# A change to a kernel

A Trainium2 kernel in raw Bass. Each change is traced through the code before it is run; then its result is given, and at the end why.

## The inputs

From the reference program:

~~~python
D_MODEL = 1024
BATCH = 1
SEQ = 1024
DEPTH = 1
N_HEADS = 8
HEAD_DIM = 64
ATT_WIDTH = N_HEADS * HEAD_DIM
PATTERNS = ((128, 1), (512, 4), (2048, 16))
SSM_GROUPS = 16
SSM_GROUP_CH = 16
SSM_WIDTH = SSM_GROUPS * SSM_GROUP_CH
SSM_STATE = 64
D_FF = 2048
CONV_W = 3
IN_WIDTH = 3 * ATT_WIDTH + SSM_WIDTH + 2 * D_MODEL
EPS = 1e-6
NEG_INF = -1e30
CHUNK = 128
A_GROUPS = 8
A_WIDTH = 512
A_HEAD = A_WIDTH // A_GROUPS
B_WIDTH = 512
CONV_WIDTH = 3
C_WIDTH = 512
POOL_WINDOWS = (2, 4, 8, 16)
C_GROUP = C_WIDTH // len(POOL_WINDOWS)
IN_TOTAL = 3 * A_WIDTH + 4 * B_WIDTH + 2 * C_WIDTH + 3 * D_MODEL
RMS_EPS = 1e-6
LN_EPS = 1e-5
_first_inputs = second_inputs
_narrow_inputs = second_inputs
_drawn_inputs = setup_inputs
def setup_inputs(seed=0):
    out = dict(first_inputs(seed))
    for name, value in second_inputs(seed + 1).items():
        if name != "x":
            out[name + "_2"] = value
    return out
def setup_inputs(seed=0):
    import zlib
    import numpy as np
    out = dict(_drawn_inputs(seed))
    spreads = {}
    factors = {'g_mix': 8.0,
     'b_gate': 8.0,
     'a_re': 64.0,
     'a_im': 46.8,
     'log_dt': 55.544,
     'b_re': 64.0,
     'b_im': 57.88,
     'c_re': 64.0,
     'c_im': 58.752,
     'b_glu': 8.0,
     'g_ffn': 5.034,
     'b_conv': 7.328}
    for name, (base, spread) in spreads.items():
        noise = np.random.default_rng([zlib.crc32(name.encode()), seed]).standard_normal(out[name].shape)
        drawn = base * np.exp(spread * noise) if base else spread * noise
        out[name] = __import__('jax').numpy.asarray(drawn.astype(out[name].dtype))
    for name, factor in factors.items():
        out[name] = (out[name] * factor).astype(out[name].dtype)
    return out
~~~

## The kernel

This version passes the check below. Parts that the changes do not touch are left out, as marked.

~~~python
from contextlib import ExitStack, contextmanager
import numpy as np
import concourse.bass as bass
from concourse import mybir
ACT = mybir.ActivationFunctionType
ALU = mybir.AluOpType
F32 = mybir.dt.float32
F32R = mybir.dt.float32r
P = 128
T = 1024
D = 1024
KD = D // P
HALF = 512
NB = 256
HEADS, HD = 8, 64
# ... lines 16 to 28 left out
QB = T // P
# ... lines 30 to 35 left out
N_V2, N_A, N_GA, N_B, N_GB, N_C, N_GC, N_WO, N_END = 55, 57, 61, 69, 77, 85, 89, 97, 101
# ... lines 37 to 42 left out
def units_before(n):
    return 2 * n if n <= N_PROJ else 30 + 4 * (n - N_PROJ) if n <= N_OUT else 2 * n + 8
# ... lines 45 to 47 left out
def places(rows):
    at, out = 0, {}
    for name, n in rows.items():
        out[name] = at
        at += n
    return out, at
# ... lines 54 to 59 stand in the diff
class Steps:
    def __init__(self, eng, sem):
        self.eng, self.sem, self.base, self.n = eng, sem, 0, 0
    def __call__(self, ins):
        ins.then_inc(self.sem, 1)
        self.n += 1
        self.eng.wait_ge(self.sem, self.base + self.n)
    @contextmanager
    def loop(self, trips, per):
        start = self.base + self.n
        with self.eng.Fori(0, trips) as i:
# ... lines 71 to 74 left out
def constants():
# ... lines 76 to 82 left out
    bias = np.float32(delta)[None] * slopes[:, None, None] + np.float32(log8)[None]
    inv = np.stack([1.0 / np.minimum(np.arange(1, 17), w) for w in WINDOWS])
    return dict(
        k_ident=np.eye(P, dtype=np.float32),
        k_bias=np.ascontiguousarray(bias, np.float32),
        k_inv=np.ascontiguousarray(np.broadcast_to(inv[None], (P, 4, 16)), np.float32),
    )
def build(nc, a, out):
    ctx = ExitStack()
    with ctx:
        base = -(-nc.sbuf_base // 32) * 32
        kib = 1024
        def at(name, shape, offset, dt=F32):
            return nc.alloc_sbuf_tensor_at(name, shape, dt, offset=base + offset)
        fence = ctx.enter_context(nc.sbuf_tensor("fence", [P, (nc.sbuf_top - base) // 4], F32))
        act_h = at("act_h", [P, KD, T], 0, F32R)
        act_l = at("act_l", [P, KD, T], 32 * kib, F32R)
        w_h = at("w_h", [P, 2, KD, NB], 64 * kib, F32R)
        w_l = at("w_l", [P, 2, KD, NB], 80 * kib, F32R)
        in2_h = at("in2_h", [P, 4, T], 96 * kib, F32R)
        in2_l = at("in2_l", [P, 4, T], 112 * kib, F32R)
        raw = at("raw", [P, 2, KD, NB], 128 * kib)
# ... lines 105 to 111 left out
        ident = keep("ident", [P, P])
# ... lines 113 to 116 left out
        eps_rms = keep("eps_rms", [P, 1])
# ... lines 118 to 138 left out
        bn = keep("bn", [P, QB, 6])
        bn_mv = keep("bn_mv", [P, QB, 2])
        ln_rstd = keep("ln_rstd", [P, QB])
        assert spot[0] <= 160 * kib, spot[0] / kib
        x_tok = at("x_tok", [P, QB, D], 96 * kib)
# ... lines 144 to 148 left out
        ada_w = at("ada_w", [P, N_ADA_EARLY, KD, NB], 0)
        sq = at("sq", [P, 2, T], 192 * kib)
        diag = at("diag", [P, QB, P], 192 * kib)
        diag_a = at("diag_a", [P, 2, QB // 2, P], 120 * kib)
        diag_b = at("diag_b", [P, 2, QB // 2, P], 200 * kib)
        acc = at("acc", [P, T], 203 * kib)
        acc2 = at("acc2", [P, 2, T], 56 * kib)
        stat = at("stat", [P, 6, QB], 207 * kib)
# ... lines 157 to 178 left out
        v_st = at("v_st", [P, 2, QB, P], 120 * kib)
        bias = at("bias", [P, 2, T], 146 * kib + 512)
        ada_lo = at("ada_lo", [P, KD // 2, NB], 154 * kib + 512)
        ada_hi = at("ada_hi", [P, KD // 2, NB], 200 * kib)
# ... lines 183 to 187 left out
        ada_part = at("ada_part", [P, 2, NB], 182 * kib)
        o_tok = at("o_tok", [P, QB, ATT], 184 * kib)
# ... lines 190 to 204 left out
        vg = at("vg", [P, QB, W2], 160 * kib)
        a_u = at("a_u", [P, 2, T], 176 * kib)
        a_z = at("a_z", [P, 2, T], 184 * kib)
        a_s = at("a_s", [P, T], 192 * kib)
        merged = at("merged", [P, KD, T], 160 * kib)
        br = at("br", [P, 2, T], 192 * kib)
        br2 = at("br2", [P, T], 200 * kib)
        pool_in = [br[:, 1, :], br2[:]]
# ... lines 213 to 220 stand in the diff
        STAGED = 5
        def prob_of(t):
            return (prob_short if t % 2 else prob_long)[:, t // 2 % 2, :]
        def prob_t_of(t):
            return pt_short if t % 2 else pt_long
        ps = ctx.enter_context(nc.psum_tensor("ps", [P, 4, T], F32))
# ... lines 227 to 230 left out
        v_d = nc.dram_tensor("v_scratch", [QB, P, ATT], F32).ap()
# ... lines 232 to 236 left out
        names = """vec_in const_in late_in g_row_in dve act colt colt_read c_ready consts_ready tr
# ... lines 238 to 243 left out
            pool_done cz_read cp_ready ch_ready sa_ready pa_read sb_ready pb_read mb_ready sc_ready pc_read
            mc_ready m2_high m2_ready s5_in mod2_ready passed
            ln_var ln_std ch_done y_ready otr2 ostd orow""".split()
# ... lines 247 to 252 left out
        h_back, x2_back, row_out = pair("h_back"), pair("x2_back"), pair("row_out")
        x_in, dt_in = pair("x_in", QB // 2), ctx.enter_context(nc.semaphore("dt_in"))
# ... lines 255 to 258 left out
        def col_a(name, j=0, n=1):
            return cols_a[:, at_a[name] + j:at_a[name] + j + n]
        def col_b(name, j=0, n=1):
            return cols_b[:, at_b[name] + j:at_b[name] + j + n]
        def weights(name, col, n=NB, row=0, k=KD):
            w = a[name][0]
# ... lines 265 to 270 stand in the diff
            sp.dma_start(ident[:], a["k_ident"]).then_inc(s["const_in"], 16)
            for t in range(0, QB, 2):
                sp.dma_start(x_tok[:, t:t + 2, :], a["x"][0].rearrange("(t p) d -> p t d", p=P)[:, t:t + 2, :])\
                  .then_inc(x_in[t // 2], 16)
            for t, rr in enumerate((ROWS_A, ROWS_B)):
                for name, r0 in places(rr)[0].items():
# ... lines 277 to 281 left out
            def ada_pair(i):
                for b in (2 * i, 2 * i + 1):
                    sp.dma_start(ada_w[:, b, :, :], weights("w_ada", bass.ds(b * NB, NB))).then_inc(ada0_in[i], 16)
            def first(k, col):
                sp.dma_start(raw[:, k, :, :], weights("w_in", bass.ds(col, NB))).then_inc(w_in_[k], 16)
# ... lines 287 to 291 left out
            sp.wait_ge(s["h_ready"], QB)
            sp.dma_start(h_d.rearrange("c p t -> p c t"), h_t[:]).then_inc(s["h_out"], 16)
            for m, name in enumerate(("b_re", "b_im")):
                sp.dma_start(b_in[:, m], a[name][0].rearrange("(t g) n c -> (g n) t c", g=2)).then_inc(s["s5_in"], 16)
            for m, name in enumerate(("c_re", "c_im")):
# ... lines 297 to 302 left out
            def load(n, k, name, col, row=0, kc=KD):
                sp.wait_ge(s["w_split"], n - 1)
                sp.sem_inc(s["passed"], 1)
                sp.dma_start(raw[:, k, 0:kc, :],
                             weights(name, bass.ds(col, NB), row=row, k=kc)).then_inc(w_in_[k], 16)
            def load_qkv(m):
                load(N_QKV + m, (N_QKV + m) % 2, "w_in", m * NB)
            def load_gate(m):
                load(N_GATE + m, (N_GATE + m) % 2, "w_in", 3 * ATT + SSM + m * NB)
# ... lines 312 to 352 left out
            def head(h):
                e, row = h % 2, slice(HD * (h % 2), HD * (h % 2) + HD)
                for half in range(2):
                    dst = slice(HD * half, HD * half + HD)
                    sp.dma_start(q2[dst, e, :].bitcast(F32), qk_d[h // 2, row, :]).then_inc(head_in[e], 16)
                    sp.dma_start(k_ll[dst, e, :].bitcast(F32), qk_d[KA + h // 2, row, :]).then_inc(head_in[e], 16)
            def head_bias(h):
                sp.dma_start(bias[:, h % 2, :], a["k_bias"][h]).then_inc(bias_in[h % 2], 16)
# ... lines 361 to 363 left out
            def ada(b, half):
                sp.dma_start((ada_hi if half else ada_lo)[:],
                             weights("w_ada", bass.ds((N_ADA_EARLY + b) * NB, NB), row=half * D // 2, k=KD // 2))\
                  .then_inc(ada_in[half], 16)
            def proj(j):
# ... lines 369 to 371 left out
                sp.dma_start(raw[:, n % 2, 0:KA, :],
                             weights("w_proj_att", bass.ds(j * NB, NB), k=KA)).then_inc(w_in_[n % 2], 16)
                sp.dma_start(raw[:, n % 2, KA:KA + 2, :],
                             weights("w_proj_ssm", bass.ds(j * NB, NB), k=2)).then_inc(ws_in[n % 2], 16)
# ... lines 376 to 446 left out
            load(N_OUT + 1, 0, "w_out", NB)
            sp.wait_ge(s["h_out"], 16)
            sp.wait_ge(s["gemm"], units_before(N_OUT))
# ... lines 450 to 453 left out
            for k in range(2):
                load(N_OUT + 2 + k, 1 - k, "w_out", (2 + k) * NB)
            with sp.Fori(0, 4) as q:
                for p in range(2):
                    for k in range(2):
                        load(8 * q + N_FFN + 2 * p + k, 1 - k, "w_up", q * 512 + (k * FF + p * NB))
                for p in range(2):
                    for k in range(2):
# ... lines 462 to 465 left out
                        sp.dma_start(raw[:, 1 - k, 0:4, :],
                                     wd[:, bass.ds(q * 4, 4), (2 * p + k) * NB:(2 * p + k + 1) * NB])\
# ... lines 468 to 481 left out
            def gate2(n0, g, name):
                with sp.Fori(0, 4) as j:
                    load(2 * j + n0, 1, "w_in_2", j * NB + (GATE2 + g * D))
                    load(2 * j + n0 + 1, 0, name, j * NB, kc=K2)
            pair2(N_V2, IN2["v"] * W2, IN2["v"] * W2 + NB)
            for p in range(2):
                pair2(N_A + 2 * p, IN2["u"] * W2 + p * NB, IN2["za"] * W2 + p * NB)
# ... lines 489 to 493 left out
            for p in range(2):
                pair2(N_B + 4 * p, IN2["xb"] * W2 + p * NB, IN2["cg"] * W2 + p * NB)
                pair2(N_B + 4 * p + 2, IN2["bg"] * W2 + p * NB, IN2["zb"] * W2 + p * NB)
            gate2(N_GB, 1, "w_pb_2")
            for p in range(2):
                pair2(N_C + 2 * p, IN2["xc"] * W2 + p * NB, IN2["zc"] * W2 + p * NB)
            gate2(N_GC, 2, "w_pc_2")
            pair_wo = [(N_WO, 1), (N_WO + 1, 0)]
            for n, k in pair_wo:
                load(n, k, "w_o_2", (n - N_WO) * NB)
            sp.wait_ge(s["m2_ready"], KD)
            for half in range(2):
                sp.dma_start(y_t[:, 4 * half:4 * half + 4, :], x2_d[4 * half:4 * half + 4].rearrange("c p t -> p c t"))\
                  .then_inc(x2_back[half], 16)
            sp.dma_start(g_row[:], a["final_g_2"].partition_broadcast(P)).then_inc(s["g_row_in"], 16)
# ... lines 509 to 515 stand in the diff
        @block.gpsimd
        def _(pool):
            nc.gpsimd.memset(ones[:], 1.0).then_inc(s["consts_ready"], 1)
            nc.gpsimd.memset(eps_rms[:], RMS_EPS).then_inc(s["consts_ready"], 1)
            nc.gpsimd.memset(eps_sq[:], RMS_EPS * RMS_EPS).then_inc(s["consts_ready"], 1)
            def split(n, k, landed, before=None, kc=KD, landed_ssm=None):
# ... lines 522 to 528 left out
                for half, done in enumerate((s["w_half"], s["w_split"])):
                    c = slice(half * kc // 2, (half + 1) * kc // 2)
                    nc.gpsimd.tensor_scalar(w_h[:, k, c, :], src[:, c, :], 1.0, None, ALU.mult).then_inc(s["w_high"], 1)
                    pool.wait_ge(s["w_high"], 2 * n + half + 1)
                    nc.gpsimd.tensor_tensor(w_l[:, k, c, :], src[:, c, :],
                                            w_h[:, k, c, :].bitcast(F32), ALU.subtract).then_inc(done, 1)
            def single(n, kc=KD, landed_ssm=None):
                split(n, n % 2, 16 * (n // 2 + 1), units_before(n - 1) if n >= 2 else None, kc, landed_ssm)
            def pairs(n0, trips, kcs=(KD, KD)):
                m = len(kcs)
                with pool.Fori(0, trips) as i:
                    for k, kc in enumerate(kcs):
                        n = n0 + k
                        split(i * m + n, n % 2, i * (8 * m) + 16 * (n // 2 + 1),
                              i * (2 * m) + units_before(n - 1), kc)
            stage_step = Steps(pool, s["staged"])
            def stage(h):
                e = h % 2
                own, other = slice(0, HD), slice(HD, P)
# ... lines 548 to 574 left out
            split(N_A, N_A % 2, 16 * (N_A // 2 + 1), units_before(N_V2) + 3)
# ... lines 576 to 586 left out
            pairs(N_WO, 2)
        @block.tensor
        def _(pe):
            def product_half(dst, k, cg, kc, high, low, th, kw=0, rest=None, each=None, base=0, after={}):
                tok = slice(HALF * th, HALF * th + HALF)
                for c in range(kc):
                    if rest is not None and c == kc // 2:
                        split_done(rest)
                    if each is not None:
                        pe.wait_ge(each, base + c + 1)
                    for p, (w, x) in enumerate(((w_h, high), (w_h, low), (w_l, high))):
# ... lines 598 to 602 left out
            def product(dst, k, cg, kc, high, low, kw=0, rest=None, each=None):
                for th in range(2):
                    last = product_half(dst, k, cg, kc, high, low, th, kw, None if th else rest, None if th else each)
                return last
            def product_pair(slots, k, kc, high, low, ready, base=0, split=None):
                for c in range(kc):
                    if split is not None and c == 0:
                        pe.wait_ge(s["w_half"], split + 1)
                    if split is not None and c == kc // 2:
                        split_done(split)
                    pe.wait_ge(ready, base + (c + 1))
                    for cg in range(2):
                        for th in range(2):
                            tok = slice(HALF * th, HALF * th + HALF)
                            for p, (w, x) in enumerate(((w_h, high), (w_h, low), (w_l, high))):
                                last = nc.tensor.matmul(slot(slots[cg])[:, tok], w[:, k, c, P * cg:P * cg + P], x[:, c, tok],
                                                        start=(c == 0 and p == 0), stop=(c == kc - 1 and p == 2),
                                                        skip_group_check=True)
                        if c == kc - 1:
                            last.then_inc(s["gemm"], 1)
            def rows_chunk(dst, k, t0, t, c):
                tok = slice((t0 + t) * P, (t0 + t + 1) * P)
                for p, (w, x) in enumerate(((w_h, act_h), (w_h, act_l), (w_l, act_h))):
                    last = nc.tensor.matmul(dst[:, NB * t:NB * t + NB], x[:, c, tok], w[:, k, c, :],
# ... lines 627 to 634 left out
            def split_done(n):
                pe.wait_ge(s["w_split"], n + 1)
            def qkv_unit(j):
# ... lines 638 to 640 left out
                elif j % 2 == 0:
                    split_done(n)
                for th in range(2):
                    pe.wait_ge(s["qkv_read"], AHEAD + (2 * j + th - 1 if j else 0))
                    if j < 2 * KA:
                        last = product_half(slot(0), n % 2, j % 2, KD, act_h, act_l, th, rest=None if j or th else n)
# ... lines 647 to 725 left out
            pe.wait_ge(s["h_ready"], QB)
            nc.tensor.transpose(slot(3)[:, 0:P], rows[:, 0, :], ident[:])
            nc.tensor.transpose(slot(3)[:, P:P + n_b], rows[0:n_b, 1, :], ident[0:n_b, 0:n_b]).then_inc(s["colt"], 1)
# ... lines 729 to 881 left out
            for j in range(KA):
                split_done(N_PROJ + j)
                for cg in range(2):
# ... lines 885 to 888 left out
                    product(slot(2 * cg + 1), (N_PROJ + j) % 2, cg, 2, ys_h, ys_l, kw=KA).then_inc(s["gemm"], 1)
                    first = s["ot_ready"] if j == 0 and cg == 0 else None
                    product(slot(2 * cg), (N_PROJ + j) % 2, cg, KA, o_h, o_l, each=first).then_inc(s["gemm"], 1)
# ... lines 892 to 896 left out
            for cg in range(2):
                product(slot(2 + cg), 0, cg, KD, act_h, act_l).then_inc(s["gemm"], 1)
# ... lines 899 to 910 left out
            def up_first(i, off):
# ... lines 912 to 918 left out
                for cg in range(2):
                    product(slot(2 + cg), 0, cg, KD, act_h, act_l).then_inc(s["gemm"], 1)
            def up_second(i, off):
                def at_q(m, k):
                    return k + m * off if i is None else i * m + (k + m * off)
                for b in range(2):
                    split_done(at_q(8, N_FFN + 2 + b))
                    for cg in range(2):
                        pe.wait_ge(s["v_read"] if b else s["a_read"], at_q(4, cg + 1))
                        product(slot(2 * b + cg), 1 - b, cg, KD, act_h, act_l).then_inc(s["gemm"], 1)
            def down(i, off, end):
# ... lines 930 to 934 left out
                for u in range(2, end):
# ... lines 936 to 939 left out
                    product(slot(u % 4), 1 - (u // 2) % 2, u % 2, 4, in2_h, in2_l).then_inc(s["gemm"], 1)
# ... lines 941 to 947 left out
            product_half(slot(0), 1, 0, KD, act_h, act_l, 1, each=s["u_ready"], base=U_FFN + KD).then_inc(s["gemm"], 1)
            product_half(slot(1), 1, 1, KD, act_h, act_l, 1).then_inc(s["gemm"], 1)
            product_half(slot(2), 0, 0, KD, act_h, act_l, 1).then_inc(s["gemm"], 1)
            product(slot(3), 0, 1, KD, act_h, act_l).then_inc(s["gemm"], 1)
# ... lines 952 to 965 left out
            for th in range(2):
                for u in range(4, KD):
# ... lines 968 to 972 left out
                    product_half(slot(u % 4), 1 - (u // 2) % 2, u % 2, 4, in2_h, in2_l, th,
                                 rest=None if th or u % 2 else n).then_inc(s["gemm"] if th else s["first_half"], 1)
# ... lines 975 to 978 left out
            def rows_of(h, b, t):
                return ps[:, h + t // 2 * 2, HALF * (t % 2) + NB * b:HALF * (t % 2) + NB * b + NB]
            def rows_tile(h, b, t, c):
                tok = slice((4 * h + t) * P, (4 * h + t + 1) * P)
                for p, (w, x) in enumerate(((w_h, act_h), (w_h, act_l), (w_l, act_h))):
# ... lines 984 to 988 left out
            for c in range(KD):
                if c == KD // 2:
                    split_done(N_V2)
# ... lines 992 to 999 left out
            split_done(N_V2 + 1)
# ... lines 1001 to 1019 left out
            for p in range(2):
                for b in range(2):
                    split_done(N_A + 2 * p + b)
                    for cg in range(2):
# ... lines 1024 to 1029 left out
                        product(slot(cg), 1 - b, cg, KD, act_h, act_l).then_inc(s["gemm"], 1)
                        if p == 0 and b == 0 and cg == 0:
                            pe.wait_ge(s["v2_read"], 4)
                            for g in range(8):
                                last = nc.tensor.transpose(slot(2)[:, P * g:P * g + P], ws_tok[:, P * g:P * g + P], ident[:])
# ... lines 1035 to 1037 left out
                for cg in range(2):
                    if p:
                        pe.wait_ge(s["sg_read"], cg + 1)
                    for g in range(2):
                        grp = 2 * (2 * p + cg) + g
                        for t in range(QB):
# ... lines 1044 to 1047 left out
            def gate_loop(n0, ready, gate_read, p_read, free, gates=0):
                pe.wait_ge(free, 4)
                with pe.Fori(0, 2) as j:
                    for i in range(4):
# ... lines 1052 to 1056 left out
                        for cg in range(2):
                            pe.wait_ge(p_read if b else gate_read, AHEAD + 4 * j + 2 * (i // 2))
                            if b:
                                product(slot(2 - gates + cg), 0, cg, K2, in2_h, in2_l, rest=None if cg else n).then_inc(s["gemm"], 1)
                            else:
                                product(slot(gates + cg), 1, cg, KD, act_h, act_l, rest=None if cg else n).then_inc(s["gemm"], 1)
            gate_loop(N_GA, s["a_ready"], s["sa_ready"], s["pa_read"], s["az_read"])
            pe.wait_ge(s["sa_ready"], AHEAD + KD)
            for p in range(2):
                for b, before in enumerate((s["bg_read"], s["bz_read"])):
                    split_done(N_B + 4 * p + b)
                    if p == 0 and b:
                        pe.wait_ge(s["pa_read"], AHEAD + KD)
                    for cg in range(2):
                        if p:
                            pe.wait_ge(before, cg + 1)
                        product(slot(2 * b + cg), 1 - b, cg, KD, act_h, act_l).then_inc(s["gemm"], 1)
                for b, free in enumerate((s["xb_read"], s["bc_read"])):
                    split_done(N_B + 4 * p + 2 + b)
                    for cg in range(2):
                        pe.wait_ge(free, 2 * p + cg + 1)
                        product(slot(2 * b + cg), 1 - b, cg, KD, act_h, act_l).then_inc(s["gemm"], 1)
            gate_loop(N_GB, s["b_ready"], s["sb_ready"], s["pb_read"], s["bg_read"])
            pe.wait_ge(s["sb_ready"], AHEAD + KD)
            for p in range(2):
                for b in range(2):
                    split_done(N_C + 2 * p + b)
                    if p == 0 and b:
                        pe.wait_ge(s["pb_read"], AHEAD + KD)
                    for cg in range(2):
                        if p:
                            pe.wait_ge(s["cz_read"] if b else s["cp_ready"], cg + 1)
                        product(slot(2 * b + cg), 1 - b, cg, KD, act_h, act_l).then_inc(s["gemm"], 1)
                for cg in range(2):
                    c = 2 * p + cg
                    pe.wait_ge(s["pooled"], c + 1)
                    for th in range(2):
                        tok = slice(HALF * th, HALF * th + HALF)
                        last = nc.tensor.matmul(slot(cg)[:, tok], w_pool[:, c, :], pool_in[c % 2][:, tok],
                                                start=True, stop=True)
# ... lines 1097 to 1118 stand in the diff
            step = Steps(act, s["act"])
            for t in range(QB):
                act.wait_ge(x_in[t // 2], 16)
                step(A.activation(sq[:, t % 2, :], x_tok[:, t, :], ACT.Square, accum_out=stat[:, 2, t:t + 1]))
            act.wait_ge(s["colt_read"], 1)
            A.activation(c_act[:], col_a("c", 0, KD), ACT.Silu).then_inc(s["c_ready"], 1)
            act.wait_ge(dt_in, 16)
            for g in range(2):
                own = slice(NSTATE * g, NSTATE * g + NSTATE)
# ... lines 1128 to 1130 left out
            for i in range(LOGC + 1):
                step(A.activation(mag[:, :, i], par[:, 2, :], ACT.Exp, scale=float(2**i)))
# ... lines 1133 to 1136 left out
            A.activation(stat[:, 0, :], stat[:, 2, :], ACT.Sqrt, scale=1.0 / D, bias=eps_rms[:]).then_inc(s["std_ready"], 1)
            def root(sums, th, src, row=0):
                act.wait_ge(s["sums_ready"], sums)
                A.activation(stat[:, row, 4 * th:4 * th + 4], src, ACT.Sqrt, scale=1.0 / D, bias=eps_rms[:])\
                 .then_inc(s["std_ready"], 1)
            def root_table():
                A.activation(stat[:, 5, 0:1], eps_rms[:], ACT.Sqrt)
            def norm_high(before, tok, buf, shift, after={}):
                for c in range(KD):
                    act.wait_ge(s["t_ready"], before + c + 1)
                    A.activation(act_h[:, c, tok], buf(c % 2), ACT.Identity, bias=shift(c) if shift else 0.0)\
# ... lines 1148 to 1150 left out
            def row(i):
                act.wait_ge(s["ada_row"], i + 1)
                A.activation(ada_w[0:1, 2 * i:2 * i + 2, 0, :],
                             slot(i // 2)[0:1, HALF * (i % 2):HALF * (i % 2) + 2 * NB].rearrange("p (b n) -> p b n", b=2),
                             ACT.Copy).then_inc(s["row_copied"], 1)
            for i in range(ROWS):
                row(i)
            act.wait_ge(s["mod_ready"], 1)
            norm_high(0, slice(0, T), lambda i: nrm[:, i, :], lambda c: mod[:, c:c + 1])
# ... lines 1160 to 1165 left out
            def qkv(j):
# ... lines 1167 to 1169 left out
                for th in range(2):
                    tok = slice(HALF * th, HALF * th + HALF)
                    if th:
                        act.wait_ge(s["gemm"], units_before(N_QKV) + j + 1)
# ... lines 1174 to 1179 left out
                else:
                    b, h = j // 2 - KA, j % 2
                    act.dma_start(v_d[4 * h:4 * h + 4, :, NB * b:NB * b + NB].rearrange("t p n -> p t n"),
# ... lines 1183 to 1202 left out
            def glu():
                for o in range(2):
                    act.wait_ge(s["s5_pe"], S5_PE["glu_done"] + o)
                    A.activation(sig[:, o, :], slot(2 + o), ACT.Sigmoid, bias=col_a("b_glu", o)).then_inc(s["s5_act"], 1)
# ... lines 1207 to 1216 left out
            def softmax(t):
# ... lines 1218 to 1221 left out
                A.activation(prob_of(t)[:, 0:n], prob_of(t)[:, 0:n], ACT.Exp, scale=-1.0,
                             bias=neg_max[:, t % 4:t % 4 + 1], accum_out=den[:, t % 4:t % 4 + 1])\
                 .then_inc(s["p_ready"], 1)
            def transposed(t):
# ... lines 1226 to 1232 left out
                keys = slice(HALF if qb >= 4 else 0, (qb + 1) * P)
                A.activation(prob_t_of(t)[:, keys], slot(2)[:, keys], ACT.Copy)\
                 .then_inc(s["ptc1"] if qb >= 4 else s["ptshort"], 1)
            def gate_logits(g):
# ... lines 1237 to 1239 left out
                if th:
                    act.wait_ge(s["gemm"], units_before(N_GATE) + j + 1)
                else:
                    act.wait_ge(s["first_half"], HALF_GATE + j + 1)
                A.activation(gate_st[:, g % 2, :], slot(1)[:, HALF:T], ACT.Identity, bias=col_a("b_gate", j))\
# ... lines 1245 to 1276 left out
            for c in range(KD):
                act.wait_ge(s["mix_ready"], c + 1)
                A.activation(act_h[:, c, :], mix[:, 0, :], ACT.Copy).then_inc(s["mh_ready"], 1)
                if c + 2 < KD:
                    gate_sigmoid(c + 2)
            def square(c, th=None):
# ... lines 1283 to 1287 left out
                A.activation(dst, h_t[:, c, tok], ACT.Square).then_inc(s["sq_ready"], 1)
# ... lines 1289 to 1302 left out
            base_f = units_before(N_FFN)
            with act.Fori(0, 4) as q:
                for p in range(2):
                    for cg in range(2):
# ... lines 1307 to 1312 left out
                        A.activation(conv[:, cg, :], slot(cg), ACT.Identity,
                                     scale=cols_b[:, bass.ds(4 * q + (at_b["w_conv"] + c), 1)],
                                     bias=cols_a[:, bass.ds(4 * q + (at_a["b_conv"] + c), 1)]).then_inc(s["acc_ready"], 1)
# ... lines 1316 to 1323 left out
            def square2(c, th=None):
                tok = slice(0, T) if th is None else slice(HALF * th, HALF * th + HALF)
# ... lines 1326 to 1329 left out
                A.activation(dst, h_t[:, c, tok], ACT.Square).then_inc(s["sq_ready"], 1)
            def roots(th):
                cols = slice(4 * th, 4 * th + 4)
                for m, (row, eps) in enumerate(((0, eps_sq), (3, eps_rms))):
                    act.wait_ge(s["ms2_ready"], 2 * th + 2)
                    A.activation(stat[:, row, cols], stat[:, 2 if m else 0, cols], ACT.Sqrt, scale=1.0 / D, bias=eps[:])\
# ... lines 1336 to 1349 left out
            norm_high(U_IN2, slice(0, HALF), lambda i: first_buf[i], None,
                      {1: lambda: square2(6, 1), 3: lambda: square2(7, 1)})
            roots(1)
            norm_high(U_IN2 + KD, slice(HALF, T), lambda i: second_buf[i], None,
# ... lines 1354 to 1359 left out
            for h in range(2):
                for m in range(2):
                    act.wait_ge(s["gemm"], units_before(N_V2) + 2 * h + 2)
# ... lines 1363 to 1365 left out
            A.activation(ln_rstd[:], ln_rstd[:], ACT.Sqrt).then_inc(s["ln_std"], 1)
            act.wait_ge(x2_out[1], 16)
            base_a = units_before(N_A)
# ... lines 1369 to 1381 left out
            def gates2(n0, done, ready, gates=0):
                with act.Fori(0, 4) as j:
                    for cg in range(2):
                        act.wait_ge(s["gemm"], 4 * j + units_before(n0) + cg + 1)
# ... lines 1386 to 1390 left out
            base_b = units_before(N_B)
# ... lines 1392 to 1407 left out
            base_c = units_before(N_C)
# ... lines 1409 to 1426 left out
                    act.wait_ge(s["cp_ready"], c + 1)
                    A.activation(in2_h[:, c, :], br[:, cg, :], ACT.Copy).then_inc(s["ch_ready"], 1)
            act.wait_ge(s["ch_done"], K2)
            gates2(N_GC, s["mc_ready"], s["sc_ready"], gates=2)
            for c in range(KD):
                act.wait_ge(s["mc_ready"], AHEAD + c + 1)
# ... lines 1433 to 1440 stand in the diff
            v = nc.vector
            step = Steps(dve, s["dve"])
            for t in range(QB):
                dve.wait_ge(s["tr"], t + 1)
                v.tensor_copy(h_t[:, :, P * t:P * t + P], slot(t % 4).rearrange("p (c t) -> p c t", c=KD)).then_inc(s["h_ready"], 1)
            dve.wait_ge(s["colt"], 1)
# ... lines 1447 to 1451 left out
            angles, turns, rest, comp = (prep[:, i, :, :] for i in range(4))
# ... lines 1453 to 1459 left out
            step(v.scalar_tensor_tensor(rest, turns, -TWO_PI_PARTS[0], angles, ALU.mult, ALU.add))
            for part in TWO_PI_PARTS[1:]:
                step(v.scalar_tensor_tensor(rest, turns, -part, rest, ALU.mult, ALU.add))
            step(v.tensor_scalar(rest, rest, 3.1415925, -3.1415925, ALU.min, ALU.max))
            step(v.scalar_tensor_tensor(comp, rest, -1.0, rest, ALU.mult, ALU.min))
            v.tensor_scalar(comp, comp, np.pi / 2, None, ALU.add).then_inc(s["s5_dve"], 1)
            dve.wait_ge(s["s5_act"], S5_ACT["turn_ready"])
            for m, ab in enumerate((abr, abi)):
# ... lines 1468 to 1473 left out
            step(v.reciprocal(rcp, den_))
# ... lines 1475 to 1494 left out
            def on_diagonal(d, x):
                n = x.shape[1]
                v.tensor_tensor(d, ident[:].unsqueeze(1).to_broadcast([P, n, P]),
                                x.unsqueeze(2).to_broadcast([P, n, P]), ALU.mult).then_inc(s["diag_ready"], 1)
            def one_over_root(count, cols=slice(0, QB)):
                dve.wait_ge(s["std_ready"], count)
                step(v.reciprocal(stat[:, 1, cols], stat[:, 0, cols]))
            def norm(before, tok, buf, g, shift, rstd, after={}):
# ... lines 1503 to 1507 left out
                for c in range(KD):
                    dve.wait_ge(s["hi_ready"], before + c + 1)
                    high = act_h[:, c, tok].bitcast(F32)
                    if shift is None:
                        ins = v.tensor_tensor(act_l[:, c, tok], buf(c % 2), high, ALU.subtract)
                    else:
                        ins = v.scalar_tensor_tensor(act_l[:, c, tok], buf(c % 2), shift(c), high, ALU.add, ALU.subtract)
# ... lines 1515 to 1525 left out
            def doubled(table, n, by):
# ... lines 1527 to 1529 left out
                for m, op in enumerate((ALU.subtract, ALU.add)):
# ... lines 1531 to 1545 left out
            norm(0, slice(0, T), lambda i: nrm[:, i, :], gain[:, 0], lambda c: mod[:, c:c + 1], slot(3))
# ... lines 1547 to 1554 left out
            for m, (x, y, op) in enumerate(((0, 1, ALU.subtract), (1, 0, ALU.add))):
# ... lines 1556 to 1567 left out
            for m, (x, y, op) in enumerate(((0, 1, ALU.subtract), (1, 0, ALU.add))):
# ... lines 1569 to 1623 left out
            def smallest(t):
# ... lines 1625 to 1635 left out
                v.tensor_tensor_reduce(out=prob_of(t)[:, 0:n], in0=slot(t % 2)[:, 0:n],
                                       in1=bias[:, h % 2, T - n:T], scale=-0.125, scalar=3e38,
                                       op0=ALU.add, op1=ALU.min,
                                       accum_out=neg_max[:, t % 4:t % 4 + 1]).then_inc(s["sm_ready"], 1)
# ... lines 1640 to 1707 left out
            with step.loop(2, 4) as i:
                for b in range(2):
                    for cg in range(2):
                        c = 2 * b + cg
                        dve.wait_ge(s["gate_sig"], 4 * i + c + 1)
                        dve.wait_ge(s["gemm"], 8 * i + units_before(N_PROJ) + 4 * b + 2 * cg + 2)
# ... lines 1714 to 1723 left out
            def residual(c, th=None):
# ... lines 1725 to 1728 left out
                else:
                    dve.wait_ge(s["gemm"], units_before(N_OUT) + c + 1)
# ... lines 1731 to 1859 left out
            norm(U_IN2, slice(0, HALF), lambda i: first_buf[i], gain2, None, slot(1)[:, 0:HALF],
# ... lines 1861 to 1865 left out
            norm(U_IN2 + KD, slice(HALF, T), lambda i: second_buf[i], gain2, None, slot(3)[:, HALF:T])
# ... lines 1867 to 1869 left out
            for t in range(QB):
# ... lines 1871 to 1874 left out
            step(v.reciprocal(ln_rstd[:], ln_rstd[:]))
            dve.wait_ge(s["late_in"], 16 * 13)
            for t in range(QB):
# ... lines 1878 to 1881 left out
                if t < QB - 1:
# ... lines 1883 to 1887 left out
            for c in range(K2):
# ... lines 1889 to 1892 left out
                v.tensor_tensor(a_s[:].rearrange("p (n t) -> p n t", t=P), slot(2 + cg).rearrange("p (n t) -> p n t", t=P),
                                bs_row[:, c:c + 1, :].to_broadcast([P, QB, P]), ALU.add).then_inc(s["sg_read"], 1)
# ... lines 1895 to 1901 left out
            def gated(n0, sig, p_read, done, add, trips=4, p=2):
                with step.loop(trips, 0) as j:
                    for cg in range(2):
                        m = merged[:, bass.ds(2 * j + cg, 1), :].rearrange("p a n -> p (a n)")
                        dve.wait_ge(sig, AHEAD + 2 * j + cg + 1)
                        dve.wait_ge(s["gemm"], 4 * j + units_before(n0 + 1) + cg + 1)
# ... lines 1908 to 1917 left out
            base_b = units_before(N_B)
# ... lines 1919 to 1974 left out
            gated(N_GC, s["sc_ready"], s["pc_read"], s["mc_ready"], True, 3, p=0)
            def merged_low(c):
                dve.wait_ge(s["m2_high"], c + 1)
                v.tensor_tensor(act_l[:, c, :], merged[:, c, :], act_h[:, c, :].bitcast(F32), ALU.subtract)\
                 .then_inc(s["m2_ready"], 1)
            for c in range(KD - 2):
                merged_low(c)
            for c in (KD - 2, KD - 1):
                cg = c % 2
                dve.wait_ge(s["sc_ready"], AHEAD + c + 1)
                dve.wait_ge(s["gemm"], units_before(N_WO) - 1 + cg)
                v.tensor_tensor(br[:, cg, :], br[:, cg, :], slot(cg), ALU.mult).then_inc(s["pc_read"], 1)
                dve.wait_ge(s["pc_read"], AHEAD + c + 1)
# ... lines 1988 to 2004 stand in the diff
    from concourse.bass_utils import run_bass_kernel_spmd
    nc = bacc.Bacc("TRN2", target_bir_lowering=False, num_devices=1)
    arrays, aps = {}, {}
    for name, value in {**inputs, **constants()}.items():
        value = np.ascontiguousarray(value)
        arrays[f"in_{name}"] = value
        aps[name] = nc.dram_tensor(f"in_{name}", value.shape, mybir.dt.from_np(value.dtype), kind="ExternalInput").ap()
    out = nc.dram_tensor("out", (1, T, D), F32, kind="ExternalOutput").ap()
    build(nc, aps, out)
    return run_bass_kernel_spmd(nc, [arrays], core_ids=[0]).results[0]["out"]
~~~

## The check

Each version is built for the chip and then run in the instruction-level simulator with its race detector on. The run must end, and the outputs must be finite and agree with the reference within bounds. A version can fail by a data race, a semaphore race, a deadlock, NaN or inf, wrong values, a read of memory that it has not written, or a refusal by the build. The simulator fills memory that was never written with NaN and refuses most reads of bytes that still belong to an earlier tile. The race detector takes semaphore waits and drains, with what follows from them, as order. Queue order serves between TensorE's matmuls and transposes, except in the row-tile case below; on another engine it does not order a compute instruction's write after an earlier compute instruction's read, whatever the distance. It also counts as data races, when nothing orders them, two engines on one PSUM bank and 32-partition quadrant, reads included; two matmuls from different row tiles of one tiling mode into one bank and quadrant; and two Pool instructions in which different Q7 cores both read or both write the same 16 partitions, the cores being counted from each operand's start partition. A wait on an engine's compute instruction covers its earlier compute instructions. Most reads of SBUF or PSUM bytes last written under another tensor's name are refused, padding included.

## Change 1, to the kernel above

~~~diff
--- before.py
+++ after.py
@@ -54,6 +54,7 @@
 AHEAD = 3
 HALF_QKV, HALF_GATE, HALF_OUT, HALF_DOWN = 0, 12, 28, 32
 SQ_DOWN = 11
+LAST_C = 6
 U_FFN, U_IN2 = 8, 24
 RAISED = """gate_read qkv_read o_ready proj_read out_read down_read y_ready pv f_ready pa_read
     pb_read pc_read mb_ready mc_ready sa_ready sb_ready sc_ready pt0 sm_ready""".split()
@@ -213,8 +214,8 @@
         y_t = at("y_t", [P, KD, T], 160 * kib)
         o_row = at("o_row", [P, 2, D], 192 * kib)
         g_row = at("g_row", [P, D], 200 * kib)
-        o_sq = at("o_sq", [P, D], 64 * kib)
-        o_ssq = at("o_ssq", [P, 3, QB], 68 * kib)
+        o_sq = at("o_sq", [P, LAST_C * P], 96 * kib)
+        o_ssq = at("o_ssq", [P, 5, QB], 104 * kib)
         tiles = [(h, qb) for h in range(HEADS) for long in range(QB - 1, QB // 2 - 1, -1) for qb in (long, QB - 1 - long)]
         NT = len(tiles)
         NH = QB
@@ -265,6 +266,8 @@
             return w[row:row + k * P, :].rearrange("(k p) n -> p k n", p=P)[:, :, col]
         def slot(i):
             return ps[:, i, :]
+        def last_of(m, t):
+            return slot(2 + m)[:, HALF * (t % 2):HALF * (t % 2) + NB]
         block = ctx.enter_context(nc.Block())
         @block.sync
         def _(sp):
@@ -509,7 +512,7 @@
             for n, k in pair_wo:
                 load(n + 2, k, "w_o_2", (n + 2 - N_WO) * NB)
             for t in range(QB):
-                sp.wait_ge(s["orow"], t + 1)
+                sp.wait_ge(s["orow"], 2 * t + 2)
                 sp.dma_start(out[0, t * P:(t + 1) * P, :], o_row[:, t % 2, :]).then_inc(row_out[t % 2], 16)
             for k in range(2):
                 sp.wait_ge(row_out[k], 16 * QB // 2)
@@ -1097,22 +1100,41 @@
                     last.then_inc(s["pool_done"], 1)
             gate_loop(N_GC, s["ch_done"], s["sc_ready"], s["pc_read"], s["cz_read"], gates=2)
             pe.wait_ge(s["sc_ready"], AHEAD + KD)
-            with pe.Fori(0, 2) as i:
-                pe.wait_ge(s["y_ready"], 4 * i + (AHEAD - 2))
-                split_done(2 * i + N_WO)
-                product_pair((2, 3), 1, KD, act_h, act_l, s["m2_ready"])
-                split_done(2 * i + N_WO + 1)
-                pe.wait_ge(s["pc_read"], AHEAD + KD)
-                pe.wait_ge(s["y_ready"], 4 * i + AHEAD)
-                for cg in range(2):
-                    product(slot(cg), 0, cg, KD, act_h, act_l).then_inc(s["gemm"], 1)
-            pe.wait_ge(s["y_ready"], AHEAD + KD)
-            for t in range(QB):
-                if t >= 4:
-                    pe.wait_ge(s["orow"], t - 3)
+            pe.wait_ge(s["y_ready"], AHEAD - 2)
+            split_done(N_WO)
+            product_pair((2, 3), 1, KD, act_h, act_l, s["m2_ready"])
+            split_done(N_WO + 1)
+            pe.wait_ge(s["pc_read"], AHEAD + KD)
+            for cg in range(2):
+                product(slot(cg), 0, cg, KD, act_h, act_l).then_inc(s["gemm"], 1)
+            split_done(N_WO + 2)
+            for cg in range(2):
+                pe.wait_ge(s["y_ready"], AHEAD + cg + 1)
+                product(slot(2 + cg), 1, cg, KD, act_h, act_l).then_inc(s["gemm"], 1)
+            def last_columns(t):
+                pe.wait_ge(s["y_ready"], AHEAD + (5 if t < 2 else LAST_C + t - 1))
                 for c in range(KD):
-                    last = nc.tensor.transpose(slot(t % 4)[:, P * c:P * c + P], y_t[:, c, P * t:P * t + P], ident[:])
+                    tok = slice(t * P, (t + 1) * P)
+                    for p, (w, x) in enumerate(((w_h, act_h), (w_h, act_l), (w_l, act_h))):
+                        last = nc.tensor.matmul(last_of(0, t), x[:, c, tok], w[:, 0, c, :],
+                                                start=(c == 0 and p == 0), stop=(c == KD - 1 and p == 2))
+                last.then_inc(s["gemm"], 1)
+            def to_rows(t):
+                if t == 0:
+                    pe.wait_ge(s["y_ready"], AHEAD + LAST_C)
+                    pe.wait_ge(x2_back[1], 16)
+                if t >= 2:
+                    pe.wait_ge(s["orow"], 2 * (t - 1))
+                for c in range(KD):
+                    dst = slot(t % 2)[:, P * c:P * c + P] if c < LAST_C else last_of(1, t)[:, P * (c - LAST_C):P * (c - LAST_C) + P]
+                    last = nc.tensor.transpose(dst, y_t[:, c, P * t:P * t + P], ident[:])
                 last.then_inc(s["otr2"], 1)
+            split_done(N_WO + 3)
+            for t in range(QB - 1):
+                last_columns(t)
+                to_rows(t)
+            to_rows(QB - 1)
+            last_columns(QB - 1)
         @block.scalar
         def _(act):
             A = nc.scalar
@@ -1433,8 +1455,11 @@
                 A.activation(act_h[:, c, :], merged[:, c, :], ACT.Copy).then_inc(s["m2_high"], 1)
             for t in range(QB):
                 act.wait_ge(s["otr2"], t + 1)
-                step(A.activation(o_sq[:], slot(t % 4), ACT.Square, accum_out=o_ssq[:, 0, t:t + 1]))
-                A.activation(o_ssq[:, 1, t:t + 1], o_ssq[:, 0, t:t + 1], ACT.Sqrt, scale=1.0 / D, bias=eps_rms[:])\
+                step(A.activation(o_sq[:], slot(t % 2)[:, 0:LAST_C * P], ACT.Square, accum_out=o_ssq[:, 0, t:t + 1]))
+                step(A.activation(o_ssq[:, 1, t:t + 1], o_ssq[:, 0, t:t + 1], ACT.Identity, scale=1.0 / D, bias=eps_rms[:]))
+                act.wait_ge(s["y_ready"], AHEAD + LAST_C + t + 1)
+                step(A.activation(o_sq[:, 0:NB], o_row[:, t % 2, LAST_C * P:D], ACT.Square, accum_out=o_ssq[:, 2, t:t + 1]))
+                A.activation(o_ssq[:, 3, t:t + 1], o_ssq[:, 2, t:t + 1], ACT.Sqrt, scale=1.0 / D, bias=o_ssq[:, 1, t:t + 1])\
                  .then_inc(s["ostd"], 1)
         @block.vector
         def _(dve):
@@ -1988,17 +2013,25 @@
                 v.tensor_tensor(merged[:, c, :], merged[:, c, :], br[:, cg, :], ALU.add).then_inc(s["mc_ready"], 1)
             for c in (KD - 2, KD - 1):
                 merged_low(c)
-            for c in range(KD):
+            for c in range(LAST_C):
                 dve.wait_ge(x2_back[c // 4], 16)
                 dve.wait_ge(s["gemm"], units_before(N_WO) + c + 1)
                 v.tensor_tensor(y_t[:, c, :], y_t[:, c, :], slot((c + 2) % 4), ALU.add).then_inc(s["y_ready"], 1)
             dve.wait_ge(s["g_row_in"], 16)
             for t in range(QB):
-                dve.wait_ge(s["ostd"], t + 1)
-                step(v.reciprocal(o_ssq[:, 2, t:t + 1], o_ssq[:, 1, t:t + 1]))
+                most, rest = slice(0, LAST_C * P), slice(LAST_C * P, D)
+                row = o_row[:, t % 2, :]
                 if t >= 2:
                     dve.wait_ge(row_out[t % 2], 16 * (t // 2))
-                v.scalar_tensor_tensor(o_row[:, t % 2, :], slot(t % 4), o_ssq[:, 2, t:t + 1], g_row[:],
+                dve.wait_ge(s["otr2"], t + 1)
+                step(v.tensor_copy(row[:, rest], last_of(1, t)))
+                dve.wait_ge(s["gemm"], units_before(N_WO) + LAST_C + t + 1)
+                v.tensor_tensor(row[:, rest], row[:, rest], last_of(0, t), ALU.add).then_inc(s["y_ready"], 1)
+                dve.wait_ge(s["ostd"], t + 1)
+                step(v.reciprocal(o_ssq[:, 4, t:t + 1], o_ssq[:, 3, t:t + 1]))
+                v.scalar_tensor_tensor(row[:, rest], row[:, rest], o_ssq[:, 4, t:t + 1], g_row[:, rest],
+                                       ALU.mult, ALU.mult).then_inc(s["orow"], 1)
+                v.scalar_tensor_tensor(row[:, most], slot(t % 2)[:, most], o_ssq[:, 4, t:t + 1], g_row[:, most],
                                        ALU.mult, ALU.mult).then_inc(s["orow"], 1)
 def kernel(**inputs):
     import concourse.bacc as bacc
~~~

### Trace

1. Hunks in order.
- `LAST_C = 6` is new.
- `o_sq` becomes [P, 768] at 96 KiB (3072 bytes, ends at 99 KiB); `o_ssq` becomes [P, 5, 8] at 104 KiB.
- `last_of(m, t)`: 256 columns of `slot(2 + m)` from column 512·(t % 2). With `ps` [P, 4, 1024] fp32, slot i is banks 2i and 2i+1. So `last_of(0, t)` is bank 4 or 5 and `last_of(1, t)` bank 6 or 7.
- SP: the `orow` wait becomes 2t+2.
- PE: the `Fori` over `w_o_2` is unrolled. Block 3 is computed token-major by `last_columns`; `to_rows` transposes into `slot(t % 2)` and `last_of(1, t)`. The last tile has the order swapped.
- ACT: two Squares, an Identity and a Sqrt per tile, with a new `y_ready` wait.
- DVE: the residual loop runs 6 chunks; per tile a copy, an add, a reciprocal and two `scalar_tensor_tensor`, giving `y_ready` +1 and `orow` +2.

2. Counts. `units_before(97)` = 2·97+8 = 202. `gemm` goes to 204 in `product_pair`, 206 after slots 0 and 1, 208 after slots 2 and 3, then 209+t from `last_columns(t)`. DVE waits for 203..208 for c = 0..5, reading slots 2, 3, 0, 1, 2, 3, and for 202+6+t+1 = 209+t in the tile loop. These match. `y_ready` is in `RAISED`; the old final wait `AHEAD + KD` = 11 after 8 increments implies a start of 3. It reaches 4+c after chunk c, 9 after chunk 5, and 10+t after tile t's add. ACT waits for 3+6+t+1 = 10+t, which matches.

3. Pool's weight split. `pairs(N_WO, 2)` waits, by `before`, for `gemm` ≥ 4i + `units_before(n-1)`. Blocks 99 and 100 need 204 and 206, both reached before PE waits at `split_done(99)` and `split_done(100)`. The buffers are n % 2 = 1, 0, 1, 0, and PE uses k = 1, 0, 1 and `w[:, 0, c, :]`. Buffer 0 stays live to the end, and `o_sq`/`o_ssq` have left `w_h` (64–80 KiB).

4. The new place of `o_sq` and `o_ssq`. 96–112 KiB is `in2_h`, last read by PE in `gate_loop(N_GC, ...)`. ACT's first write follows `otr2` ≥ 1, incremented by a later PE transpose, which covers earlier PE instructions. Rows 0 to 4 of `o_ssq` are each written before their read: 0 by `accum_out`, 1 by Identity, 2 by `accum_out`, 3 by Sqrt, 4 by the reciprocal. The first three are in `step`, Sqrt raises `ostd`, and the reciprocal is in `step`. Both `o_sq` writes are in `step`.

5. Overwriting slots in the unrolled part. Is slot 2 or 3 rewritten while DVE reads it? `pe.wait_ge(s["y_ready"], AHEAD + cg + 1)` = 4, 5 follows chunks 0 and 1. The removed wait `y_ready ≥ 4i + AHEAD` was 3 at i = 0, already met at the start; at i = 1 it guarded a rewrite of slots 0 and 1 by block 3, which is gone. The `pc_read` wait remains. `last_columns(0)` writes bank 4 after `y_ready` ≥ 8, i.e. chunk 4's read of slot 2. `to_rows(0)` waits for 9, which frees slots 0, 1 and 3 and orders all `y_t` writes; `x2_back[1]` ≥ 16 orders the loaded chunks 6 and 7.

6. Reuse of banks 4 to 7 across tiles. `last_columns(t)`, t ≥ 2, waits for 3+6+t−1 = 8+t = 10+(t−2): the add of tile t−2, the last reader of that bank. t = 2 needs 10; t = 7 needs 15. `to_rows(t)` waits for `orow` ≥ 2(t−1), both final writes of tile t−2, which come after its copy from `last_of(1)` and, through `ostd`, after ACT's read of `slot(t % 2)`. Each `last_columns` group owns its bank, so no `first_mm` clears an open group.

7. Two engines on one bank within a tile. The Trainium skill, PSUM — Partial Sum Buffer, states that any two engines on one bank and quadrant collide, reads included. After `otr2` ≥ t+1, ACT reads columns 0:768 of `slot(t % 2)` (banks 0–1 or 2–3), while DVE reads bank 6 or 7, then 4 or 5. DVE reads `slot(t % 2)` only after `ostd` ≥ t+1. Until tile t's add, PE meanwhile works on tile t+1, with the other parity in all three places. At t = 7, `last_columns(7)` writes bank 5 while DVE copies bank 7 and ACT reads banks 2–3: disjoint. Each DVE instruction takes one PSUM tensor input.

8. `o_row` at 192–200 KiB, over `br`. The first write under the new name is now the copy at t = 0, after `otr2` ≥ 1. DVE's last read of `br` is the `mc_ready` add; `merged_low` waits for `m2_high`, which ACT raises after `mc_ready`, so that read is ordered. PE's reads of `pool_in` precede the `otr2` transpose. The copy is in `step` before the add reads it. The add is ordered before the in-place scaling by `y_ready` → ACT Square (`step`) → Sqrt → `ostd`, a chain that also covers ACT's read of `row[:, rest]`. For t ≥ 2, `row_out[t % 2]` ≥ 16·(t//2) precedes the copy; that DMA waited for `orow` ≥ 2(t−2)+2, so both scalings of t−2 are done. The two scalings write disjoint columns.

9. Semaphore thresholds. Each of `orow`, `y_ready` (DVE), `ostd` (ACT), `otr2` and `gemm` (PE) has one incrementing engine here. The Trainium skill, PSUM — Partial Sum Buffer, states that VectorE's queue is strict FIFO. The two back-to-back `orow` increments are waited on only at even values (2t+2, 2(t−1)), which need both. The lines that create the semaphores are left out.

10. Deadlock. Tile 0: PE `last_columns(0)` (8), `to_rows(0)` (9); DVE copy, add (`gemm` 209), `y_ready` 10; ACT `ostd` 1; `orow` 2. Tile 2: `last_columns(2)` needs 10 and `to_rows(2)` needs `orow` 2, both from tile 0. Tile 7: `to_rows(7)` needs `orow` 12 (tile 5), and `last_columns(7)` needs 15 (tile 5's add); then `gemm` = 216 = 202+6+7+1. Every wait points to an earlier tile.

11. Values. `last_columns` takes `x[:, c, tok]` as lhsT and `w[:, 0, c, :]` as rhs, the form of `rows_chunk`, giving [tokens, 256] for block `N_WO + 3`, columns 768:1024. The residual for those columns is the transpose of `y_t` chunks 6 and 7, which DVE no longer alters. The root is sqrt(ssq_rest/D + ssq_most/D + eps), the full RMS. `act_l` reads are ordered by the `m2_ready` waits in `product_pair`.

12. Weighing. No step found a fault. The riskiest new access is the PE write into `last_of(0, t)` while DVE still reads that bank for tile t−2, closed by `pe.wait_ge(s["y_ready"], AHEAD + (5 if t < 2 else LAST_C + t - 1))`. Next is ACT's read of `o_row`, closed by the `y_ready` and `ostd` waits. The version is expected to pass.

Verdict before the run: it passes the check (chance of passing: 85 in 100).

### Result

The version passed the check. It also gave the right result on a Trainium2 chip.

## Why change 1 passed

A near version failed with a data race:

~~~text
PsumBankConflict: PSUM bank conflict (core 0): DVE READ(ps) and the earlier Activation READ(ps) both use PSUM bank 1, partitions 0-31, and nothing orders them: the earlier instruction is Activation instruction #480 and engine DVE is only synchronized with Activation instructions through #479.
Prior Instruction I-12352 : ACT Activation wait:S[otr2]>=1 out=[dt.float32@o_sq_155_set:[[768, 128], [1, 768]], dt.float32@o_ssq_156_set:[[40, 128], [1, 1]]] in=[dt.float32@ps_set:[[4096, 128], [1, 768]], 0, 1, 0] func=ActivationFunctionType.Square  update:S[act]++1
[cut]
~~~

From that version to this one:

~~~diff
--- before.py
+++ after.py
@@ -267,6 +267,6 @@
         def slot(i):
             return ps[:, i, :]
-        def last_of(t):
-            return slot(2 + t % 4 // 2)[:, HALF * (t % 2):HALF * (t % 2) + NB]
+        def last_of(m, t):
+            return slot(2 + m)[:, HALF * (t % 2):HALF * (t % 2) + NB]
         block = ctx.enter_context(nc.Block())
         @block.sync
@@ -1113,9 +1113,9 @@
                 product(slot(2 + cg), 1, cg, KD, act_h, act_l).then_inc(s["gemm"], 1)
             def last_columns(t):
-                pe.wait_ge(s["y_ready"], AHEAD + (5 if t < 2 else 6 if t < 4 else LAST_C + t - 3))
+                pe.wait_ge(s["y_ready"], AHEAD + (5 if t < 2 else LAST_C + t - 1))
                 for c in range(KD):
                     tok = slice(t * P, (t + 1) * P)
                     for p, (w, x) in enumerate(((w_h, act_h), (w_h, act_l), (w_l, act_h))):
-                        last = nc.tensor.matmul(last_of(t), x[:, c, tok], w[:, 0, c, :],
+                        last = nc.tensor.matmul(last_of(0, t), x[:, c, tok], w[:, 0, c, :],
                                                 start=(c == 0 and p == 0), stop=(c == KD - 1 and p == 2))
                 last.then_inc(s["gemm"], 1)
@@ -1127,5 +1127,6 @@
                     pe.wait_ge(s["orow"], 2 * (t - 1))
                 for c in range(KD):
-                    last = nc.tensor.transpose(slot(t % 2)[:, P * c:P * c + P], y_t[:, c, P * t:P * t + P], ident[:])
+                    dst = slot(t % 2)[:, P * c:P * c + P] if c < LAST_C else last_of(1, t)[:, P * (c - LAST_C):P * (c - LAST_C) + P]
+                    last = nc.tensor.transpose(dst, y_t[:, c, P * t:P * t + P], ident[:])
                 last.then_inc(s["otr2"], 1)
             split_done(N_WO + 3)
@@ -2023,8 +2024,8 @@
                 if t >= 2:
                     dve.wait_ge(row_out[t % 2], 16 * (t // 2))
+                dve.wait_ge(s["otr2"], t + 1)
+                step(v.tensor_copy(row[:, rest], last_of(1, t)))
                 dve.wait_ge(s["gemm"], units_before(N_WO) + LAST_C + t + 1)
-                dve.wait_ge(s["otr2"], t + 1)
-                step(v.tensor_copy(row[:, rest], last_of(t)))
-                v.tensor_tensor(row[:, rest], row[:, rest], slot(t % 2)[:, rest], ALU.add).then_inc(s["y_ready"], 1)
+                v.tensor_tensor(row[:, rest], row[:, rest], last_of(0, t), ALU.add).then_inc(s["y_ready"], 1)
                 dve.wait_ge(s["ostd"], t + 1)
                 step(v.reciprocal(o_ssq[:, 4, t:t + 1], o_ssq[:, 3, t:t + 1]))
~~~

The tightest place is the start of each tile in the last loop: `otr2` ≥ t+1 releases ACT and DVE together. ACT squares `slot(t % 2)[:, 0:LAST_C * P]`, 768 fp32 columns, which fill the slot's first bank and half of its second (banks 0 and 1 at t = 0).

The near version transposed all eight chunks into `slot(t % 2)`, and DVE's add read `slot(t % 2)[:, rest]`, columns 768:1024, in bank 1. Within the tile it had waited only on `gemm`, `otr2`, its own `step` and, from t = 2, `row_out`, none of which follows that Square. The message names bank 1 and the Square I-12352; the DVE line is cut, but `otr2` ≥ 1 places the Square in tile 0, and there the add is the only DVE read of bank 1 not ordered against it: the copy reads `last_of(0)`, bank 4, and the scaling of `slot(t % 2)` follows `ostd`.

The rule is in the message and in the Trainium skill, PSUM — Partial Sum Buffer: two engines on one bank and quadrant collide, even two reads of disjoint columns. The two agree.

The passing version sends chunks 6 and 7 to `last_of(1, t)`, bank 6 or 7, and adds `last_of(0, t)`, bank 4 or 5. The Square is unchanged; DVE now reads `slot(t % 2)` only after `dve.wait_ge(s["ostd"], t + 1)`. Each `last_of(0, t)` bank is reused every two tiles, so the wait became `AHEAD + LAST_C + t - 1`, that is 8+t, the add of tile t−2; a version without it was not run.

The trace in hindsight. Step 7 decided it: ACT on banks 0–1 or 2–3, DVE on 6 or 7 and 4 or 5 until `ostd`. The last sentence of step 10 is too wide: in the tile loop, from t = 2 on, PE's waits point to an earlier tile, while ACT and DVE also wait within their own tile, in a chain without a cycle.

Step 2 inferred that `y_ready` starts at 3 from `RAISED` and the old wait; the lines that raise it are left out. Step 9 rested on left-out semaphore lines, and step 11 on `rows_chunk`, partly left out. The passing check settles these three. Step 12 ranked the reuse of `last_of(0, t)` as riskiest, while the near version failed at the ACT and DVE reads of step 7.

To carry over. When one semaphore releases ScalarE and VectorE onto PSUM together, turn each engine's column range into bank numbers up to the first wait between them; disjoint columns and read-only access do not make a shared bank safe.
